# A change to a kernel

A Trainium2 kernel in raw Bass. Each change is traced through the code before it is run; then its result is given, and at the end why.

## The inputs

From the reference program:

~~~python
D_MODEL = 1024
BATCH = 1
SEQ = 512
DEPTH = 2
GRID_W = 64
CTX_LEN = 256
N_MIXERS = 2
N_FNET_LAYERS = (DEPTH + 1) // 2
N_RWKV_LAYERS = DEPTH // 2
N_VRES_LAYERS = N_RWKV_LAYERS - 1
FNET_GROUPS = 4
FNET_GROUP_DIM = D_MODEL // FNET_GROUPS
HEAD_SIZE = 64
N_HEADS = D_MODEL // HEAD_SIZE
D_DECAY_LORA = 64
D_AAA_LORA = 64
D_MV_LORA = 32
D_GATE_LORA = 128
N_DIRS = 2
N_EXPERTS = 16
D_EXPERT = 1024
CAPACITY_FACTOR = 2
NORM_EPS = 1e-6
LNX_EPS = 64e-5
CHUNK = 128
D_MIX = D_MODEL
GMLP_HEADS = 4
GMLP_HEAD_DIM = 64
GMLP_W = GMLP_HEADS * GMLP_HEAD_DIM
SSD_HEADS = 6
SSD_HEAD_DIM = 64
SSD_W = SSD_HEADS * SSD_HEAD_DIM
SSD_GROUPS = 2
SSD_STATE = 64
SSD_CONV = 4
SSD_XBC = SSD_W + 2 * SSD_GROUPS * SSD_STATE
MLA_HEADS = 6
MLA_NOPE = 64
MLA_ROPE = 32
MLA_V = 64
MLA_W = MLA_HEADS * MLA_V
MLA_Q_RANK = 384
MLA_KV_RANK = 256
ROPE_BASE = 10000.0
D_FF = 4 * D_MODEL
EPS = 1e-6
IN_WIDTHS = (2 * GMLP_W, SSD_W, SSD_XBC, SSD_HEADS, MLA_Q_RANK, MLA_KV_RANK, MLA_ROPE)
def setup_inputs(seed=0):
    out = dict(first_inputs(seed))
    for name, value in second_inputs(seed + 1).items():
        if name != "x":
            out[name + "_2"] = value
    return out
def setup_inputs(seed=0):
    import zlib
    import numpy as np
    out = dict(_drawn_inputs(seed))
    spreads = {}
    factors = {'ada_b': 3.055,
     'fnet_bo': 8.0,
     'rw_w1': 3.51,
     'rw_w2': 3.481,
     'rw_lnx_b': 8.0,
     'gmlp_v_norm_g_2': 8.0,
     'gmlp_b_s_2': 8.0,
     'ssd_conv_b_2': 2.832,
     'ssd_norm_g_2': 4.084,
     'mla_q_norm_g_2': 8.0,
     'mla_kv_norm_g_2': 8.0,
     'final_norm_g_2': 2.816}
    for name, (base, spread) in spreads.items():
        noise = np.random.default_rng([zlib.crc32(name.encode()), seed]).standard_normal(out[name].shape)
        drawn = base * np.exp(spread * noise) if base else spread * noise
        out[name] = __import__('jax').numpy.asarray(drawn.astype(out[name].dtype))
    for name, factor in factors.items():
        out[name] = (out[name] * factor).astype(out[name].dtype)
    return out
~~~

## The kernel

This version passes the check below. Parts that the changes do not touch are left out, as marked.

~~~python
import math
from contextlib import ExitStack
import numpy as np
import concourse.bass as bass
from concourse import mybir
F32 = mybir.dt.float32
F32R = mybir.dt.float32r
ALU = mybir.AluOpType
ACT = mybir.ActivationFunctionType
AX = mybir.AxisListType.X
P = 128
D = 1024
KT = D // P
TX, TC = 512, 256
TA = TX + TC
# ... lines 16 to 32 left out
    off, at = 0, {}
# ... lines 34 to 38 left out
        at[name] = off
# ... lines 40 to 117 left out
def tile_shape(name, src):
    if src is None:
        return None
    if name[:4] == "ada.":
        return D, 256
# ... lines 123 to 125 left out
def build(nc, a, out, table):
    marks = {}
    ctx = ExitStack()
    with ctx:
        def sb(name, shape):
            return ctx.enter_context(nc.sbuf_tensor(name, shape, F32))
        def semaphore(name):
# ... lines 133 to 137 left out
        X, X_r = both("X", [P, KT, TA])
        H, H_r = both("H", [P, KT, TA])
# ... lines 140 to 146 left out
        eps = sb("eps", [P, 4])
# ... lines 148 to 153 left out
        ps = ctx.enter_context(nc.psum_tensor("ps", [P, 8, 512], F32))
        dram = {s: nc.dram_tensor(f"st_{s}", (P, KT, TA), F32).ap() for s in STREAMS}
        values_dram = nc.dram_tensor("st_v", (TA, D), F32).ap()
        def S(off, *dims, of=scr):
            n = int(np.prod(dims))
            assert off + n <= SCRW, (off, dims)
            t = of[:, off:off + n]
            if len(dims) == 2:
                return t.rearrange("p (a b) -> p a b", b=dims[1])
            if len(dims) == 3:
                return t.rearrange("p (a b c) -> p a b c", b=dims[1], c=dims[2])
            if len(dims) == 4:
                return t.rearrange("p (a b c d) -> p a b c d", b=dims[1], c=dims[2], d=dims[3])
            return t
        sems = {
            "T": semaphore("tensor_done"), "V": semaphore("vector_done"),
            "A": semaphore("scalar_done"), "G": semaphore("pool_done"),
            "const": semaphore("constants_loaded"), "out": semaphore("output_stored"),
        }
        for i in range(NSLOT):
            sems[f"slot{i}"] = semaphore(f"weight_slot_{i}_loaded")
        for i in range(5):
            sems[f"st{i}"] = semaphore(f"stage_tile_{i}_stored_by_pool")
            sems[f"sa{i}"] = semaphore(f"stage_tile_{i}_stored_by_scalar")
        for i in range(4):
            sems[f"sg{i}"] = semaphore(f"gate_tile_{i}_stored")
        sems["wkvc"] = semaphore("scan_constants_loaded")
        for i in range(2, 7):
            sems[f"x{i}"] = semaphore(f"early_expert_weight_{i}_loaded")
        for i in range(2):
            sems[f"ld{i}"] = semaphore(f"chunk_buffer_{i}_loaded")
            for n in range(2):
                sems[f"lv{i}{n}"] = semaphore(f"values_{i}_{n}_loaded")
                sems[f"lf{i + 2 * n}"] = semaphore(f"first_values_{i + 2 * n}_loaded")
        for m in range(KT):
            sems[f"pk{m}"] = semaphore(f"bonus_operands_{m}_loaded")
            sems[f"pv{m}"] = semaphore(f"value_and_gate_{m}_loaded")
        sems["aux"] = semaphore("stage_constants_loaded")
        sems["dft"] = semaphore("dft_tables_loaded")
        tensor_done, vector_done, scalar_done, pool_done = (sems[e] for e in "TVAG")
        inputs_in, constants_in, output_out = sems["const"], sems["aux"], sems["out"]
        count = dict.fromkeys(sems, 0)
        waited = {}
        def did(e, ins, name=None, by=1):
            count[e] += by
            if name is not None:
                assert name not in marks, name
                marks[name] = (e, count[e])
        def at(step):
            e, v = table.get(step, ("T", 1)) if not table else table[step]
            return sems[e], v
        def later(eng, step):
            e, v = table.get(step, ("T", 1)) if not table else table[step]
            fresh = waited.get((eng.engine, e), 0) < v
            if fresh:
                waited[eng.engine, e] = v
            return fresh
        def own(eng, e):
            waited[eng.engine, e] = count[e]
            return sems[e], count[e]
# ... lines 214 to 235 left out
        def tile(eng, key):
            if later(eng, key):
                eng.wait_ge(*at(key))
            return ps[:, table["bank." + key][1] if table else 0, :]
# ... lines 240 to 243 left out
        when = {name: i for i, (name, _) in enumerate(plan)}
        place, before, taken = {}, {}, [(-1, None)] * NSLOT
# ... lines 246 to 271 left out
            did("V", dve.tensor_tensor(ring_r[:, s, 0:n], ring[:, s, 0:n], ring_r[:, place[name + ".hi"][0], 0:n].bitcast(F32),
                                       ALU.subtract).then_inc(vector_done, 1), "ws." + name)
# ... lines 274 to 290 left out
        def wkv_first_loads(sp):
# ... lines 292 to 316 left out
            for m in range(KT):
                if later(sp, f"go.{m}"):
                    sp.wait_ge(*at(f"go.{m}"))
                did(f"sg{m % 4}", sp.dma_start(*stored("g", m, m % 4, TX)).then_inc(sems[f"sg{m % 4}"], 16), f"s.g.{m}", by=16)
            for u, d, c, img, first in steps[1]:
                value_loads(sp, u, d, c)
        def wkv_loads(sp):
            for step in [f"s.{x}.{KT - 1}" for x in ("kk", "kka0", "kka1", "kd0", "kd1")]:
                if later(sp, step):
                    sp.wait_ge(*at(step))
            for m in range(4, KT):
                for step in (f"s.lw1.{m}", f"s.v.{m}", f"s.r.{m}", f"s.g.{m}"):
                    if later(sp, step):
                        sp.wait_ge(*at(step))
            steps = list(units())
            for n in range(1, len(steps)):
                for u, d, c, img, first in steps[n]:
                    if later(sp, f"til{u - 2}"):
                        sp.wait_ge(*at(f"til{u - 2}"))
                    for i, s, h in chunk_streams(d, img):
                        did(f"ld{d}", sp.dma_start(LD[h, d, i, :].rearrange("p (k t) -> p k t", t=CH),
                                                   dram[s][h, :, c * CH:c * CH + CH]).then_inc(sems[f"ld{d}"], 16), by=16)
                    marks[f"ld{u}"] = (f"ld{d}", count[f"ld{d}"])
                for u, d, c, img, first in steps[n] if n >= 2 else ():
                    if later(sp, f"Z{u - 4}.1"):
                        sp.wait_ge(*at(f"Z{u - 4}.1"))
                    value_loads(sp, u, d, c)
        def value_loads(eng, u, d, c):
            sem = f"lv{d}{u // 2 % 2}" if u >= 4 else f"lf{u}"
            for q in range(2):
                did(sem, eng.dma_start(SV[u // 2 % 2][d][q][rows(q), :, :],
                                       values_dram[c * CH:c * CH + CH, :].rearrange("t (j q f) -> t q j f", q=2, f=CH)[:, q]).then_inc(sems[sem], 16), by=16)
            marks[f"lv{u}"] = (sem, count[sem])
        V, A_, T_, G_ = "V", "A", "T", "G"
        def col(name, i):
            return vec[:, VEC[name] + i:VEC[name] + i + 1]
        NEXT = {"moe0": "n1", "post": "m1", "moe1": "n20", "wout0": "n30", "mlp0": "n21", "wout1": "n31", "mlp1": "end"}
        EARLY = ["m0"] + list(NEXT.values()) if STOP is None else list(NEXT.values())[:-1]
        def residual_scalar(act, tag, segs, norm, tiles=range(KT)):
            w = sum(s[1] for s in segs)
            if norm in SQUARES:
                for m in tiles:
                    if later(act, f"{tag}.x{m}"):
                        act.wait_ge(*at(f"{tag}.x{m}"))
                    for n, sq in enumerate(SQUARES[norm]):
                        scale = col("final_g", m) if n else 1.0
                        did(A_, act.activation(sq[:, m, :], X[:, m, 0:w], ACT.Square, scale=scale).then_inc(scalar_done, 1))
                    marks[f"{norm}.sq{m}"] = (A_, count[A_])
                    if norm in HIGH:
                        if later(act, f"{norm}.u{m}"):
                            act.wait_ge(*at(f"{norm}.u{m}"))
                        if norm[1] == "2":
                            slot_free(act, f"i{norm[2]}.hh.{m // 4}")
                        did(A_, act.activation(high_tile(norm, m), H[:, m, 0:TX], ACT.Copy).then_inc(scalar_done, 1), f"{HIGH[norm]}hh{m}")
                        if m in (4, 5):
                            if norm[1] == "2":
                                split_high(act, f"i{norm[2]}.cq.{m - 4}")
                            else:
                                high_weights(act, int(norm[2]), m - 4)
                return
            for m in tiles if norm in EARLY else ():
                if later(act, f"{tag}.x{m}"):
                    act.wait_ge(*at(f"{tag}.x{m}"))
                did(A_, act.activation(H[:, m, 0:w], X[:, m, 0:w], ACT.Square).then_inc(scalar_done, 1), f"{norm}.sq{m}")
        def norm_sum(dve, norm, k, w):
            if later(dve, f"{norm}.sq{k}"):
                dve.wait_ge(*at(f"{norm}.sq{k}"))
            if later(dve, f"{norm}.sq0"):
                dve.wait_ge(*at(f"{norm}.sq0"))
            if norm in SQUARES:
                for sq in SQUARES[norm]:
                    did(V, dve.tensor_tensor(sq[:, 0, :], sq[:, 0, :], sq[:, k, :], ALU.add).then_inc(vector_done, 1))
                dve.wait_ge(*own(dve, V))
                if k == KT - 1:
                    marks[f"{norm}.sum"] = (V, count[V])
                return
            did(V, dve.tensor_tensor(H[:, 0, 0:w], H[:, 0, 0:w], H[:, k, 0:w], ALU.add).then_inc(vector_done, 1))
            dve.wait_ge(*own(dve, V))
            if k == KT - 1:
                marks[f"{norm}.sum"] = (V, count[V])
        def squares_scalar(act, tag, segs):
            w = sum(s[1] for s in segs)
            for k in range(KT) if tag not in EARLY else ():
# ... lines 400 to 408 stand in the diff
                act.wait_ge(*at(f"adb.{ADA_BLOCKS * layer + 12 * n + 3}"))
            for k in range(KT):
                if later(act, f"{tag}.g{k}"):
                    act.wait_ge(*at(f"{tag}.g{k}"))
                for i, (s0, sn) in enumerate(segs):
                    did(A_, act.activation(H[:, k, s0:s0 + sn], H[:, k, s0:s0 + sn], ACT.Identity,
                                           bias=ada[:, layer, 24 * n + k, i:i + 1]).then_inc(scalar_done, 1))
                marks[f"{tag}.h{k}"] = (A_, count[A_])
                if behind:
                    behind(k)
        def norm_scalar(act, tag, segs, shift):
            squares_scalar(act, tag, segs)
            root_scalar(act, tag, segs)
            if shift:
                shift_scalar(act, tag, segs)
        def scaled_vector(dve, norm, m):
            dve.wait_ge(*own(dve, V))
            if norm in ADA_OF:
                layer, n = ADA_OF[norm]
                for i, (s0, sn) in enumerate(moe_segs(layer)):
                    did(V, dve.tensor_scalar(UM[layer][:, m, s0:s0 + sn], X[:, m, s0:s0 + sn], gsc[:, layer, n, m, i:i + 1], None, ALU.mult).then_inc(vector_done, 1))
                marks[f"{norm}.u{m}"] = (V, count[V])
                return
            l = int(norm[2])
            if norm == "n20":
                ins = dve.tensor_scalar(H[:, m, 0:TX], X[:, m, 0:TX], col("final_g", m), col("nmix", m), ALU.mult, ALU.mult)
            else:
                ins = dve.tensor_scalar(H[:, m, 0:TX], X[:, m, 0:TX], col("nmix" if norm == "n21" else "nmlp", 8 * l + m), None, ALU.mult)
            did(V, ins.then_inc(vector_done, 1), f"{norm}.u{m}")
        def low_vector(dve, norm, m):
            t0 = HIGH[norm]
            if later(dve, f"{t0}hh{m}"):
                dve.wait_ge(*at(f"{t0}hh{m}"))
            did(V, dve.tensor_tensor(H_r[:, m, 0:TX], H[:, m, 0:TX], high_tile(norm, m).bitcast(F32), ALU.subtract).then_inc(vector_done, 1), f"{t0}hl{m}")
        def sums_tensor(pe, norm):
            if later(pe, f"{norm}.sum"):
                pe.wait_ge(*at(f"{norm}.sum"))
            if norm in ADA_OF:
                for s0, sn in moe_segs(ADA_OF[norm][0]):
                    b = bank(pe, f"{norm}.ss{s0}")
                    did(T_, pe.matmul(b[:, 0:sn], ones[:, :], SQUARES[norm][0][:, 0, s0:s0 + sn], start=True, stop=True).then_inc(tensor_done, 1), f"{norm}.ss{s0}")
                return
            for n, sq in enumerate(SQUARES[norm]):
                b = bank(pe, f"{norm}.ss{n}")
                did(T_, pe.matmul(b, ones[:, :], sq[:, 0, :], start=True, stop=True).then_inc(tensor_done, 1), f"{norm}.ss{n}")
        def mean_vector(dve, norm, to, tmp=None):
            t = tile(dve, f"{norm}.ss0")
            if norm == "n20":
                did(V, dve.tensor_scalar(tmp, t, 1.0 / D, EPS, ALU.mult, ALU.add).then_inc(vector_done, 1), f"free.{norm}.ss0")
                t = tile(dve, f"{norm}.ss1")
                did(V, dve.tensor_scalar(to, t, 1.0 / D, None, ALU.mult).then_inc(vector_done, 1), f"free.{norm}.ss1")
                dve.wait_ge(*own(dve, V))
                did(V, dve.scalar_tensor_tensor(to, tmp, EPS, to, ALU.mult, ALU.add).then_inc(vector_done, 1))
            else:
# ... lines 463 to 468 stand in the diff
            for s0, sn in segs:
                b = bank(pe, f"{tag}.ss{s0}")
                did(T_, pe.matmul(b[:, 0:sn], ones[:, :], H[:, 0, s0:s0 + sn], start=True, stop=True).then_inc(tensor_done, 1), f"{tag}.ss{s0}")
        def norm_vector(dve, tag, segs, gain, shift):
            w = sum(s[1] for s in segs)
# ... lines 474 to 485 stand in the diff
                    did(V, dve.scalar_tensor_tensor(H[:, k, s0:s0 + sn], X[:, k, s0:s0 + sn], gain(i, k),
# ... lines 487 to 492 stand in the diff
                   "m0": (S(0, KT, TA),), "m1": (S(4096, KT, TX),)}
        UM = [S(6144, KT, TA), H]
        HIGH = {"n20": "n20.", "n21": "n21.", "n30": "i0.", "n31": "i1."}
        def high_tile(norm, m):
            if norm[1] == "3":
                return HHI[:, m, :]
            return ring_r[:, place[f"i{norm[2]}.hh.{m // 4}"][0], TX * (m % 4):TX * (m % 4) + TX]
        def three(pe, out, w, x, start, stop, rest=None):
            pe.matmul(out, w[1], x[0], start=start, stop=False)
            pe.matmul(rest or out, w[0], x[1], start=False, stop=False)
            return pe.matmul(out, w[0], x[0], start=False, stop=stop)
        AP_ = S(18432, 2, 256)
        ADA_OF = {"n0": (0, 0), "m0": (0, 1), "n1": (1, 0), "m1": (1, 1)}
        ada_bank = {}
        def ada_block(pe, b):
            if later(pe, "csil"):
                pe.wait_ge(*at("csil"))
            w = weight(pe, f"ada.{b}")
            ada_bank[b] = bank(pe, f"ad.{b}")
            for half in range(2):
                for c in range(4):
                    ins = pe.matmul(ada_bank[b][32 * c:32 * c + 32, 0:256], csil[:, 2 * c + half, :], w[:, 2 * c + half, :],
                                    start=half == 0, stop=half == 1)
            did(T_, ins.then_inc(tensor_done, 1), f"ad.{b}")
            marks[f"wf.ada.{b}"] = (T_, count[T_])
        def ada_turn(pe, b):
            if later(pe, f"adc.{b}"):
                pe.wait_ge(*at(f"adc.{b}"))
            for j in range(2):
                ins = pe.matmul(ada_bank[b][:, 256 + 2 * j:258 + 2 * j], AP_[:, b % 2, j * P:j * P + P],
                                vec[:, VEC["selc"]:VEC["selc"] + 2], start=True, stop=True)
            did(T_, ins.then_inc(tensor_done, 1), f"adt.{b}")
        def ada_tensor(pe, b, last=False):
            ada_block(pe, b)
            if b not in (ADA_HEAD[0], ADA_F1[0], ADA_TOPK[0], ADA_N1[0]):
                ada_turn(pe, b - 1)
            if last:
                ada_turn(pe, b)
        def ada_copy(act, b):
            if b >= 2:
                if later(act, f"adt.{b - 2}"):
                    act.wait_ge(*at(f"adt.{b - 2}"))
            t = tile(act, f"ad.{b}")
            did(A_, act.activation(AP_[:, b % 2, :], t[:, 0:256], ACT.Copy).then_inc(scalar_done, 1), f"adc.{b}")
        def ada_bias(act, b):
            t = tile(act, f"ad.{b}")
            if later(act, f"adt.{b}"):
                act.wait_ge(*at(f"adt.{b}"))
            layer, m = b // ADA_BLOCKS, 2 * (b % ADA_BLOCKS)
            for j in range(2):
                did(A_, act.activation(ada[:, layer, m + j, :], t[:, 256 + 2 * j:258 + 2 * j], ACT.Identity,
                                       bias=col("ada_b", 48 * layer + m + j)).then_inc(scalar_done, 1))
            marks[f"adb.{b}"] = marks[f"free.ad.{b}"] = (A_, count[A_])
        def ada_scalar(act, b, last=False):
            ada_copy(act, b)
            if b not in (ADA_HEAD[0], ADA_F1[0], ADA_TOPK[0], ADA_N1[0]):
                ada_bias(act, b - 1)
            if last:
                ada_bias(act, b)
        def gain_vector(dve, layer, n):
            if later(dve, f"adb.{ADA_BLOCKS * layer + 12 * n + 7}"):
                dve.wait_ge(*at(f"adb.{ADA_BLOCKS * layer + 12 * n + 7}"))
            sc = ada[:, layer, 24 * n + 8:24 * n + 16, :]
            g = vec[:, VEC["norm_g"] + 16 * layer + 8 * n:VEC["norm_g"] + 16 * layer + 8 * n + 8]
            did(V, dve.scalar_tensor_tensor(gsc[:, layer, n, :, :], sc, 1.0,
                                            g.unsqueeze(2).to_broadcast([P, KT, 2]), ALU.add, ALU.mult).then_inc(vector_done, 1))
        def gate_vector(dve, layer, n):
            if later(dve, f"adb.{ADA_BLOCKS * layer + 12 * n + 11}"):
                dve.wait_ge(*at(f"adb.{ADA_BLOCKS * layer + 12 * n + 11}"))
        def linear_tensor(pe, tag, wname, rhs, segs, ready, mtiles=8, kt=KT, between=None, behind=None):
            for m in range(mtiles):
                w = weight(pe, f"{wname}.{m // 2}")
                for s0, sn in segs:
                    b = bank(pe, f"{tag}.{m}.{s0}")
                    for k in range(kt):
                        if later(pe, ready(k)):
                            pe.wait_ge(*at(ready(k)))
# ... lines 570 to 578 left out
        def residual_vector(dve, tag, segs, gate=None, norm=None, tiles=range(KT), scale=None):
            w = sum(s[1] for s in segs)
            if gate is not None:
                gate_vector(dve, *gate)
            if norm in ADA_OF and norm in SQUARES:
                gain_vector(dve, *ADA_OF[norm])
                t = tile(dve, f"rb{ADA_OF[norm][0]}")
                did(V, dve.tensor_copy(RB, t[0:NE, 0:2]).then_inc(vector_done, 1), f"free.rb{ADA_OF[norm][0]}")
            for m in tiles:
                for i, (s0, sn) in enumerate(segs):
                    t = tile(dve, f"{tag}.{m}.{s0}")
                    x = X[:, m, s0:s0 + sn]
                    if scale is not None:
                        dve.wait_ge(*own(dve, V))
                        did(V, dve.tensor_tensor(scale[1], t, scale[0], ALU.mult).then_inc(vector_done, 1), f"free.{tag}.{m}.{s0}")
                        dve.wait_ge(*own(dve, V))
                        did(V, dve.tensor_tensor(x, scale[1], x, ALU.add).then_inc(vector_done, 1))
# ... lines 596 to 721 left out
        HT = S(0, 6, D)
        YSX = S(6144, 8, D)
        YSX_r = S(6144, 8, D, of=scr_r)
        YSC = S(14336, 4, D)
        GC = small[:, 160:172]
        YSC_r = S(14336, 4, D, of=scr_r)
        RHX = [S(off, 8, P, of=scr_r) for off in (19200, 20224, 21696)]
        RHC = [S(off, 4, P, of=scr_r) for off in (5120, 5632, 18432)]
        def YHI(j):
            if j in (1, 2):
                return X_r[:, 4 * j - 4:4 * j, TX:TA]
            if j in (3, 7):
                return H_r[:, 0:4, TX:TA] if j == 3 else H_r[:, 4:8, TX:TA]
            if j in (4, 5):
                t = ring_r[:, place["yh"][0], 1024 * (j - 4):1024 * (j - 3)]
            else:
                t = S(4096 if j == 0 else 5120, D, of=scr_r)
# ... lines 739 to 741 left out
        def gated_high(act, j):
# ... lines 743 to 755 left out
            did(A_, act.activation(YHI(j), quarters(YSX[:, j, :]), ACT.Copy, scale=GC[:, j:j + 1]).then_inc(scalar_done, 1), f"yh.{j}")
# ... lines 757 to 787 left out
        GM_r = S(19200, 6, 256, of=scr_r)
        HTL = S(0, 6, D, of=scr_r)
        HTH = [[S(10240 + D * tt if tt < 4 else 16384 + D * (tt - 4), D, of=scr_r) for tt in range(6)],
               [S(14336 + D * tt, D, of=scr_r) for tt in range(4)]]
        WORK = scr[0:NE, 19200:19200 + TA]
        AT = scr[0:NE, 20736:20736 + TA]
        AFF = S(21504, 6, NE)
        POST = S(21600, 6, NE)
        HDX = S(21696, 512)
        HIX = S(22208, 4, P)
        MX = S(22720, 8)
        M8 = scr[0:NE, 22728:22736]
        RANK = scr[0:NE, 19200 + TA:19200 + 2 * TA]
        POSM = scr[32:32 + NE, 20736:20736 + TA]
        SMX = S(0, 8, TX)
        SMX_r = S(0, 8, TX, of=scr_r)
        SMC_r = S(4096, 4, TC, of=scr_r)
        AB = S(5120, 2, 512)
        sel = S(19200, 12, P)
        def XS(q):
            return H[:, :, :].rearrange("p k t -> p (k t)")[:, 3072 * q:3072 * q + 3072].rearrange(
                "p (k e c) -> p k e c", k=KT, c=96)
        def moe_segs(i):
            return SEGS if i == 0 else XSEG
        FACTOR = 1.0
        z_banks = {}
        RSC, RB = small[:, 144:150], small[0:NE, 152:154]
        LZ = scr[0:NE, 19200 + TA:19200 + 2 * TA]
        def router_begin(pe, i):
            w = weight(pe, f"router{i}")
            if later(pe, f"adb.{ADA_BLOCKS * i + 15}"):
                pe.wait_ge(*at(f"adb.{ADA_BLOCKS * i + 15}"))
            b = bank(pe, f"rb{i}")
            for k in range(KT):
                ins = pe.matmul(b[0:NE, 0:2], w[:, k, :], ada[:, i, 24 + k, :], start=k == 0, stop=k == KT - 1)
            did(T_, ins.then_inc(tensor_done, 1), f"rb{i}")
            for s0, sn in moe_segs(i):
                z_banks[i, s0] = bank(pe, f"z{i}.{s0}")
                pinned.add((nbank[0] - 1) % 8)
        def router_part(pe, i, k):
            w = weight(pe, f"router{i}")
            if later(pe, f"m{i}.u{k}"):
                pe.wait_ge(*at(f"m{i}.u{k}"))
            for s0, sn in moe_segs(i):
                ins = pe.matmul(z_banks[i, s0][0:NE, 0:sn], w[:, k, :], UM[i][:, k, s0:s0 + sn], start=k == 0, stop=k == KT - 1)
                if k == KT - 1:
                    did(T_, ins.then_inc(tensor_done, 1), f"z{i}.{s0}")
                    marks[f"wf.router{i}"] = (T_, count[T_])
        def router_tensor(pe, i):
            router_part(pe, i, KT - 1)
            if i == 0:
                ada_tensor(pe, ADA_M0[0])
            sums_tensor(pe, f"m{i}")
            for b in range(ADA_M0[0] + 1, ADA_M0[1]) if i == 0 else ():
                ada_tensor(pe, b, b == ADA_M0[1] - 1)
            if later(pe, f"rs{i}"):
                pe.wait_ge(*at(f"rs{i}"))
            ntt = 6 if i == 0 else 4
            b = bank(pe, f"rc{i}")
            for tt in range(ntt):
                ins = pe.matmul(b[:, tt:tt + 1], small_rs[0:1, tt * P:tt * P + P], ones[0:1, 0:1], start=True, stop=True)
            did(T_, ins.then_inc(tensor_done, 1), f"rc{i}")
            if later(pe, f"lz{i}"):
                pe.wait_ge(*at(f"lz{i}"))
            b = bank(pe, f"rt{i}")
            for tt in range(ntt):
                ins = pe.transpose(b[:, tt * NE:tt * NE + NE], LZ[:, tt * P:tt * P + P], ident[0:NE, 0:NE])
            did(T_, ins.then_inc(tensor_done, 1), f"rt{i}")
            pinned.clear()
        def router_scalar(act, i):
            ntt = 6 if i == 0 else 4
            if i == 0:
                ada_scalar(act, ADA_M0[0])
            root_scalar(act, f"m{i}", moe_segs(i))
            for b in range(ADA_M0[0] + 1, ADA_M0[1]) if i == 0 else ():
                ada_scalar(act, b, b == ADA_M0[1] - 1)
            t = tile(act, f"rc{i}")
# ... lines 865 to 875 stand in the diff
                did(V, dve.scalar_tensor_tensor(LZ[:, s0:s0 + sn], t[0:NE, 0:sn], FACTOR, small_rs[0:NE, s0:s0 + sn],
                                                ALU.mult, ALU.mult).then_inc(vector_done, 1), f"free.z{i}.{s0}")
            dve.wait_ge(*own(dve, V))
            for n, (s0, sn) in enumerate(moe_segs(i)):
                did(V, dve.tensor_scalar(LZ[:, s0:s0 + sn], LZ[:, s0:s0 + sn], RB[:, n:n + 1], None, ALU.add).then_inc(vector_done, 1), f"lz{i}" if n == len(moe_segs(i)) - 1 else None)
        def experts_tensor(pe, i, gather, spread):
            def product(nm, e, stat_x, stat_c):
                bx = bank(pe, f"{nm}x{i}.{e}")
                bc = bank(pe, f"{nm}c{i}.{e}") if i == 0 else None
                for half in range(2):
                    ks = range(4 * half, 4 * half + 4)
                    for k in ks:
                        if nm != "d":
                            if later(pe, f"free.xs{i}.{e // 4}.{k}"):
                                pe.wait_ge(*at(f"free.xs{i}.{e // 4}.{k}"))
                        for n in range(2):
                            w = weight(pe, f"w{nm}{i}.{e}.{half}.{n}")
                            ins = pe.matmul(bx[64 * n:64 * n + 64, :], stat_x(k), w[:, k % 4, :], start=k == 0, stop=k == KT - 1)
                    for k in ks if i == 0 else ():
                        for n in range(4):
                            w = weight(pe, f"w{nm}{i}.{e}.{half}.{n // 2}")
                            o = 256 * (n % 2)
                            ins = pe.matmul(bc[32 * n:32 * n + 32, 0:256], stat_c(k), w[:, k % 4, o:o + 256],
                                            start=k == 0, stop=k == KT - 1)
                    if half == 0:
                        did(T_, ins.then_inc(tensor_done, 1))
                        for n in range(2):
                            marks[f"wf.w{nm}{i}.{e}.0.{n}"] = (T_, count[T_])
                did(T_, ins.then_inc(tensor_done, 1), f"{nm}x{i}.{e}")
                marks[f"{nm}c{i}.{e}"] = (T_, count[T_])
                for n in range(2):
                    marks[f"wf.w{nm}{i}.{e}.1.{n}"] = (T_, count[T_])
            def turn(e):
                if later(pe, f"hd{i}.{e}"):
                    pe.wait_ge(*at(f"hd{i}.{e}"))
                b = bank(pe, f"hx{i}.{e}")
                for f in range(4):
                    ins = pe.transpose(b[:, f * P:f * P + P], HDX[:, f * P:f * P + P], ident[:, :])
                did(T_, ins.then_inc(tensor_done, 1), f"hx{i}.{e}")
                if i == 0:
                    b = bank(pe, f"hc{i}.{e}")
                    for f in range(2):
                        ins = pe.transpose(b[:, f * P:f * P + P], HDC[:, f * P:f * P + P], ident[:, :])
                    did(T_, ins.then_inc(tensor_done, 1), f"hc{i}.{e}")
            def second(e):
                if later(pe, f"hi{i}.{e}"):
                    pe.wait_ge(*at(f"hi{i}.{e}"))
                product("d", e, lambda f: HIX[:, f % 4, 64 * (f // 4):64 * (f // 4) + 64],
                        lambda f: HIC[:, f % 2, 32 * (f // 2):32 * (f // 2) + 32])
            for e in range(NE):
                xs = XS((e // 4) % 2)
                def first(nm):
                    product(nm, e, lambda k: xs[:, k, e % 4, 0:64], lambda k: xs[:, k, e % 4, 64:96])
                if e:
                    turn(e - 1)
                first("g")
                if e:
                    second(e - 1)
                first("u")
                if e % 4 == 0 and e < 12:
                    gather(e // 4 + 1)
                if e >= 12:
                    spread(e - 12)
            turn(NE - 1)
            second(NE - 1)
        def experts_scalar(act, i, spread):
            def turned(e):
                t = tile(act, f"hx{i}.{e}")
                if e:
                    if later(act, f"dx{i}.{e - 1}"):
                        act.wait_ge(*at(f"dx{i}.{e - 1}"))
                did(A_, act.activation(HIX[:, :, :].rearrange("p f c -> p (f c)"), t, ACT.Copy).then_inc(scalar_done, 1), f"free.hx{i}.{e}")
                if i == 0:
                    t = tile(act, f"hc{i}.{e}")
                    did(A_, act.activation(HIC[:, :, :].rearrange("p f c -> p (f c)"), t[:, 0:256], ACT.Copy).then_inc(scalar_done, 1), f"free.hc{i}.{e}")
                marks[f"hi{i}.{e}"] = (A_, count[A_])
# ... lines 952 to 1012 left out
        def moe_tensor(pe, i):
            segs = moe_segs(i)
            ntt = 6 if i == 0 else 4
            for tt in range(ntt):
                if tt == 2:
                    if later(pe, f"aff{i}"):
                        pe.wait_ge(*at(f"aff{i}"))
                    for n, (s0, sn) in enumerate(segs):
# ... lines 1021 to 1091 left out
        def moe_scalar(act, i):
# ... lines 1093 to 1096 left out
            for tt in range(ntt):
                if tt == 2:
                    for s0, sn in moe_segs(i):
                        t = tile(act, f"at{i}.{s0}")
                        did(A_, act.activation(AT[:, s0:s0 + sn], t[0:NE, 0:sn], ACT.Copy).then_inc(scalar_done, 1), f"free.at{i}.{s0}")
                for half in range(2):
                    t = tile(act, f"ht{i}.{tt}.{half}")
                    did(A_, act.activation(HT[:, tt, 512 * half:512 * half + 512], t, ACT.Identity, scale=RSC[:, tt:tt + 1]).then_inc(scalar_done, 1), f"free.ht{i}.{tt}.{half}")
# ... lines 1105 to 1133 left out
        def moe_vector(dve, i):
            segs = moe_segs(i)
            ntt = 6 if i == 0 else 4
            w = TA if i == 0 else TX
# ... lines 1138 to 1147 left out
            did(V, dve.reciprocal(MX[:, 0:ntt], MX[:, 0:ntt]).then_inc(vector_done, 1))
# ... lines 1149 to 1151 left out
            for s0, sn in segs:
# ... lines 1153 to 1163 left out
            for s0, sn in segs:
# ... lines 1165 to 1210 left out
            if i == 1:
                residual_vector(dve, "mo1", segs, (1, 1), NEXT["moe1"])
# ... lines 1213 to 1219 left out
            for m in range(KT):
                residual_vector(dve, "mo0", segs, (0, 1), NEXT["moe0"], (m,))
# ... lines 1222 to 1233 left out
        XX = S(0, KT, TA)
        XJ = S(6144, KT, TA)
        ST = [S(12288 + TA * n, TA) for n in range(10)]
        LH = S(12288 + 10 * TA, 2, TA)
        SQ, RN, AS0, AS1 = ST[5], ST[6], ST[8], ST[9]
        KS = [ST[7], S(12288 + 12 * TA, TA)]
# ... lines 1240 to 1244 left out
        def rw_tensor(pe):
# ... lines 1246 to 1306 left out
            for n in range(4):
                w = weight(pe, f"wv.{n}")
                for tt in range(TA // P):
# ... lines 1310 to 1330 left out
        def rw_vector(dve):
# ... lines 1332 to 1335 left out
            for k in range(KT):
# ... lines 1337 to 1355 left out
                else:
                    sub(k, TX, TC - 1, TX + 1)
                    neg(XX[:, k, TA - 1:TA], H[:, k, TA - 1:TA])
            dve.wait_ge(*own(dve, V))
            def mix(n):
# ... lines 1361 to 1365 left out
                w = TX if j in (0, 5) else TA
# ... lines 1367 to 1431 left out
        def rw_scalar(act):
            def store_decay(n):
# ... lines 1434 to 1436 left out
                did(f"sa{n % 4}", act.dma_start(*stored(f"lw{d}", m, n % 4, TA)).then_inc(sems[f"sa{n % 4}"], 16), f"s.lw{d}.{m}", by=16)
            def store_keys(m):
                if later(act, f"kout.{m}"):
                    act.wait_ge(*at(f"kout.{m}"))
                for s, stream in enumerate(("kk", "kka0", "kka1", "kd0", "kd1")):
                    did(f"sa{s}", act.dma_start(*stored(stream, m, s, TA)).then_inc(sems[f"sa{s}"], 16), f"s.{stream}.{m}", by=16)
            def lora(tag, row, func, segs):
                for s0, sn in segs:
# ... lines 1445 to 1447 left out
            for d in range(2):
                for m in range(KT):
# ... lines 1450 to 1454 left out
                    for s0, sn in SEGS:
                        t = tile(act, f"zw{d}.{m}.{s0}")
                        did(A_, act.activation(ST[s][:, s0:s0 + sn], t[:, 0:sn], ACT.Sigmoid, bias=col("w0", 8 * d + m)).then_inc(scalar_done, 1), f"free.zw{d}.{m}.{s0}")
# ... lines 1458 to 1461 left out
            for m in range(KT):
# ... lines 1463 to 1470 left out
                if m:
                    for step in [f"kn.{m - 1}.{s0}" for s0, _ in SEGS]:
                        if later(act, step):
                            act.wait_ge(*at(step))
                did(A_, act.activation(SQ, KS[m % 2], ACT.Square, scale=col("kk", m)).then_inc(scalar_done, 1), f"ksq.{m}")
                if m:
                    store_keys(m - 1)
                for d, AS in ((0, AS0), (1, AS1)):
                    for s0, sn in SEGS:
                        t = tile(act, f"a{d}.{m}.{s0}")
                        did(A_, act.activation(AS[:, s0:s0 + sn], t[:, 0:sn], ACT.Sigmoid, bias=col("a0", 8 * d + m)).then_inc(scalar_done, 1), f"free.a{d}.{m}.{s0}")
                marks[f"as.{m}"] = (A_, count[A_])
                for s0, sn in SEGS:
                    t = tile(act, f"kn.{m}.{s0}")
                    did(A_, act.activation(RN[:, s0:s0 + sn], t[:, 0:sn], ACT.Abs_reciprocal_sqrt, bias=eps[:, 2:3]).then_inc(scalar_done, 1), f"free.kn.{m}.{s0}")
# ... lines 1486 to 1520 left out
        def rw_pool(pool):
# ... lines 1522 to 1525 left out
            for n in range(1, 2 * KT, 2):
                d, m = divmod(n, KT)
                store(f"lw{d}", m, n % 4, TA, f"lw{d}.{m}")
            def store_values(m):
# ... lines 1530 to 1532 left out
                did(f"st{m % 4}", pool.dma_start(values_dram.rearrange("(t p) f -> p t f", p=P)[:, 3 * h:3 * h + 3, 256 * n:256 * n + 256],
                                                 ST[m % 4][:, 0:TA].rearrange("p (t f) -> p t f", f=256)).then_inc(sems[f"st{m % 4}"], 16), f"s.v.{m}", by=16)
# ... lines 1535 to 1559 left out
        off = 12288 + 4 * TA
# ... lines 1561 to 1565 left out
        EN, CS = (take_scr(512) for _ in range(2))
        EPX = [take_scr(KT, CH + 1) for _ in range(2)]
        EP = [EPX[0][:, :, 1:CH + 1], EPX[1][:, :, 0:CH]]
        EM = [EPX[0][:, :, 0:CH], EPX[1][:, :, 1:CH + 1]]
        BK = [take_scr(KT, 2, CH) for _ in range(2)]
        MD = take_scr(2, 128)
        PT = take_scr(4, 8)
        assert off <= 12288 + 10 * TA
        off = 12288 + 10 * TA
        ZS = [take_scr(8, CH) for _ in range(2)]
        off = 12288 + 12 * TA
# ... lines 1577 to 1580 left out
        SV_ = [take_scr(8, CH) for _ in range(6)]
        AR = [[X[:, :, TX + 128 * d:TX + 128 * d + 128].rearrange("p k (s t) -> p k s t", s=2) for d in range(2)],
              [take_scr(KT, 2, CH) for _ in range(2)]]
# ... lines 1584 to 1590 left out
        SC = [[held(d, 0, NE, 128) for d in range(2)], [take_scr(NE, 128) for _ in range(2)]]
        assert off == 12288 + 4 * TA
# ... lines 1593 to 1631 left out
        def chunk_exps(act, u, d, c, img, first):
# ... lines 1633 to 1638 left out
            did(A_, act.activation(EN, CS, ACT.Exp, scale=-1.0).then_inc(scalar_done, 1), f"exps{u}")
# ... lines 1640 to 2026 left out
        def post_scalar(act):
# ... lines 2028 to 2040 left out
            for m in range(KT):
# ... lines 2042 to 2045 left out
                did(A_, act.activation(POT[m % 2], t, ACT.Abs_reciprocal_sqrt, bias=eps[:, 1:2], scale=1.0 / 64).then_inc(scalar_done, 1), f"free.va.{m}")
# ... lines 2047 to 2232 left out
        def mla_scalar(act, l):
            t0 = f"i{l}."
            def root(nm, n, c):
                if later(act, f"{t0}m{nm}"):
                    act.wait_ge(*at(f"{t0}m{nm}"))
                did(A_, act.activation(RC[:, c, :], RC[:, c, :], ACT.Abs_reciprocal_sqrt, scale=1.0 / n).then_inc(scalar_done, 1), f"{t0}r{nm}")
            hk = f"n2{l}"
            if later(act, f"{hk}.sum"):
                act.wait_ge(*at(f"{hk}.sum"))
            split_high(act, f"{t0}ckv")
            for nm, n, o in (("cq", 3, CQ), ("ckv", 2, CKV)):
                for m in range(n):
                    if nm == "ckv" and m == 1:
                        root("cq", 384, 0)
# ... lines 2247 to 2252 left out
            if later(act, f"{hk}.mean"):
                act.wait_ge(*at(f"{hk}.mean"))
            did(A_, act.activation(RMS, MEAN, ACT.Abs_reciprocal_sqrt).then_inc(scalar_done, 1))
            did(A_, act.activation(RMSH, halves(MEAN), ACT.Abs_reciprocal_sqrt).then_inc(scalar_done, 1))
            if l == 0:
                did(A_, act.activation(RMS1, MEAN1, ACT.Abs_reciprocal_sqrt).then_inc(scalar_done, 1))
            marks[f"{hk}.rms"] = (A_, count[A_])
            root("ckv", 256, 1)
# ... lines 2261 to 2276 left out
            def soft(n):
# ... lines 2278 to 2285 left out
                did(A_, act.activation(PB[:, n % 2, 0:w], t[:, 0:w], ACT.Exp, bias=AST[:, 1, n:n + 1], scale=SCALE,
# ... lines 2287 to 2301 left out
        def mla_vector(dve, l):
# ... lines 2303 to 2361 left out
            def norm(n):
# ... lines 2363 to 2366 left out
                did(V, dve.reciprocal(AST[:, 3, n:n + 1], AST[:, 2, n:n + 1]).then_inc(vector_done, 1))
# ... lines 2368 to 2381 left out
        XC, HC = X[:, :, TX:TA], H[:, :, TX:TA]
# ... lines 2383 to 2389 left out
        def mix_high(k):
# ... lines 2391 to 2393 left out
            return t[:, 2 * n:2 * n + 2, TX:TA]
# ... lines 2395 to 2561 left out
        def mix_scalar(act, l):
# ... lines 2563 to 2565 left out
            did(A_, act.activation(DTB[1], DTB[1], ACT.Exp, scale=-1.0).then_inc(scalar_done, 1))
            act.wait_ge(*own(act, A_))
            did(A_, act.activation(DTB[1], DTB[1], ACT.Ln, bias=1.0).then_inc(scalar_done, 1))
# ... lines 2569 to 2571 left out
            for m in range(5):
                if later(act, f"free.{t0}xbc{m}"):
                    act.wait_ge(*at(f"free.{t0}xbc{m}"))
                did(A_, act.activation(XBC[:, m, :], TB[:, m % 2, :], ACT.Identity, scale=col("convw", 20 * l + 15 + m),
                                       bias=col("convb", 5 * l + m)).then_inc(scalar_done, 1), f"{t0}cl{m}")
# ... lines 2577 to 2584 left out
            for tt in range(4):
                t = tile(act, f"{t0}gv{tt}")
                did(A_, act.activation(VG[:, tt, :], t[:, 0:256], ACT.Gelu_apprx_tanh, scale=RSC[:, tt:tt + 1]).then_inc(scalar_done, 1), f"free.{t0}gv{tt}")
# ... lines 2588 to 2590 left out
            did(A_, act.activation(VS[:, 1, :], VS[:, 0, :], ACT.Abs_reciprocal_sqrt, bias=eps[:, 0:1], scale=1.0 / 256).then_inc(scalar_done, 1), f"{t0}vsq")
# ... lines 2592 to 2624 left out
            for g in range(2):
                t = tile(act, f"{t0}sg{g}")
                did(A_, act.activation(RG[:, g, :], t, ACT.Abs_reciprocal_sqrt, bias=eps[:, 0:1], scale=1.0 / 192).then_inc(scalar_done, 1), f"free.{t0}sg{g}")
# ... lines 2628 to 2632 left out
        def mix_vector(dve, l):
# ... lines 2634 to 2783 left out
            for g in range(2):
                if later(dve, f"free.{t0}sg{g}"):
                    dve.wait_ge(*at(f"free.{t0}sg{g}"))
# ... lines 2787 to 2802 left out
        def low_tile(f):
# ... lines 2804 to 2806 left out
            return t[:, 2 * (f % 4):2 * (f % 4) + 2, TX:TA]
# ... lines 2808 to 2871 left out
        def mlp_scalar(act, l):
            t0 = f"i{l}."
            slots = mlp_slots(l)
            if later(act, f"n3{l}.sum"):
                act.wait_ge(*at(f"n3{l}.sum"))
# ... lines 2877 to 2895 left out
        def mlp_vector(dve, l):
# ... lines 2897 to 2900 left out
            did(V, dve.reciprocal(MSQ, MSQ).then_inc(vector_done, 1))
# ... lines 2902 to 2928 left out
        def _(sp):
# ... lines 2930 to 2937 left out
            load(X[:, :, TX:TA], a["ctxT"].rearrange("(k p) t -> p k t", p=P), "c")
# ... lines 2939 to 2978 left out
        def _(pe):
# ... lines 2980 to 3019 left out
        def _(dve):
            did(V, dve.memset(csil[:, :, :], 0.0).then_inc(vector_done, 1))
            did(V, dve.memset(ones[:, :], 1.0).then_inc(vector_done, 1))
            did(V, dve.memset(eps[:, 0:1], 1e-6).then_inc(vector_done, 1))
            did(V, dve.memset(eps[:, 1:2], 64e-5).then_inc(vector_done, 1))
            did(V, dve.memset(eps[:, 2:3], 1e-12).then_inc(vector_done, 1), "eps")
# ... lines 3026 to 3028 left out
            for st in stages():
                if st in ("n0", "n1"):
                    norm_vector(dve, st, SEGS, again(ADA_OF[st]), True)
                elif st in ("m0", "m1"):
                    router_vector(dve, int(st[1]))
                elif st == "end":
                    if STOP is None:
                        norm_vector(dve, st, XSEG, vgain("fin2", 0), False)
                    else:
                        if later(dve, "end.sq7"):
                            dve.wait_ge(*at("end.sq7"))
                        did(V, dve.tensor_copy(small[:, 0:1], small[:, 1:2]).then_inc(vector_done, 1), "end.sum")
# ... lines 3041 to 3066 left out
        def _(act):
            if later(act, "const"):
                act.wait_ge(*at("const"))
            if later(act, "eps"):
                act.wait_ge(*at("eps"))
# ... lines 3072 to 3113 left out
        def _(pool):
# ... lines 3115 to 3142 left out
    cs, sn = dft(256)
    c["dftC"] = np.concatenate([cs[:, 0:129], sn[:, 1:128]], 1)
    c["dftTc"] = np.concatenate([cs, -sn], 1)
    cs, sn = dft(TX)
# ... lines 3147 to 3179 left out
def layout(x):
    c = constants()
    n = {k: np.asarray(v) for k, v in x.items()}
    parts = {
        "norm_g": feature_cols(n["norm_g"].reshape(4, D)), "fnet_bo": feature_cols(n["fnet_bo"]),
        "mix": feature_cols(n["rw_mix"][0]), "w0": feature_cols(n["rw_w0"][0]), "a0": feature_cols(n["rw_a0"][0]),
        "kk": feature_cols(n["rw_kk"]), "ka": feature_cols(n["rw_ka"]), "rk": feature_cols(n["rw_rk"].reshape(1, D)),
# ... lines 3187 to 3201 left out
    krcat = np.zeros((2, D, P), np.float32)
    krcat[:, :, 0:6], krcat[:, :, 64:96] = w_in[:, :, 1536:1542], kr
    krcat[:, :, 96:112], krcat[:, :, 112:128] = kr[:, :, 16:], kr[:, :, :16]
    arrays = {
        "vecs": vecs, "xT": n["x"][0].T, "ctxT": n["ctx"][0].T,
        "w1cat": n["rw_w1"][0].transpose(1, 0, 2).reshape(D, P), "a1cat": n["rw_a1"][0].transpose(1, 0, 2).reshape(D, P),
        "w2cat": n["rw_w2"][0].reshape(P, D), "a2cat": n["rw_a2"][0].reshape(P, D),
# ... lines 3209 to 3224 left out
def kernel(**inputs):
# ... lines 3226 to 3229 left out
    for _ in range(2):
# ... lines 3231 to 3233 left out
        out = nc.dram_tensor("outT", (D, TX), F32, kind="ExternalOutput").ap()
# ... lines 3235 to 3237 left out
~~~

## The check

Each version is built for the chip and then run in the instruction-level simulator with its race detector on. The run must end, and the outputs must be finite and agree with the reference within bounds. A version can fail by a data race, a semaphore race, a deadlock, NaN or inf, wrong values, a read of memory that it has not written, or a refusal by the build. The simulator fills memory that was never written with NaN and refuses most reads of bytes that still belong to an earlier tile.

## Change 1, to the kernel above

~~~diff
--- before.py
+++ after.py
@@ -400,9 +400,13 @@
                 did(A_, act.activation(H[:, k, 0:w], X[:, k, 0:w], ACT.Square).then_inc(scalar_done, 1), f"{tag}.sq{k}")
         def root_scalar(act, tag, segs):
             rs = small_rs
-            for s0, sn in segs:
+            for s0, sn in segs if tag in ADA_OF else ():
+                if later(act, f"free.{tag}.ss{s0}"):
+                    act.wait_ge(*at(f"free.{tag}.ss{s0}"))
+                did(A_, act.activation(rs[:, s0:s0 + sn], NEWTON[:, 0, s0:s0 + sn], ACT.Abs_reciprocal_sqrt).then_inc(scalar_done, 1), f"root.{tag}.{s0}")
+            for s0, sn in segs if tag not in ADA_OF else ():
                 t = tile(act, f"{tag}.ss{s0}")
-                did(A_, act.activation(rs[:, s0:s0 + sn], t[:, 0:sn], ACT.Sqrt if tag in ADA_OF else ACT.Abs_reciprocal_sqrt, bias=eps[:, 0:1], scale=1.0 / D).then_inc(scalar_done, 1), f"free.{tag}.ss{s0}")
+                did(A_, act.activation(rs[:, s0:s0 + sn], t[:, 0:sn], ACT.Abs_reciprocal_sqrt, bias=eps[:, 0:1], scale=1.0 / D).then_inc(scalar_done, 1), f"free.{tag}.ss{s0}")
         def shift_scalar(act, tag, segs, behind=None):
             layer, n = ADA_OF[tag]
             if later(act, f"adb.{ADA_BLOCKS * layer + 12 * n + 3}"):
@@ -463,6 +467,19 @@
                 did(V, dve.tensor_scalar(to, t, 1.0 / D, EPS, ALU.mult, ALU.add).then_inc(vector_done, 1), f"free.{norm}.ss0")
             marks[f"{norm}.mean"] = (V, count[V])
             dve.wait_ge(*own(dve, V))
+        def newton_root(dve, tag, segs):
+            for s0, sn in segs:
+                t = tile(dve, f"{tag}.ss{s0}")
+                did(V, dve.tensor_scalar(NEWTON[:, 0, s0:s0 + sn], t[:, 0:sn], 1.0 / D, 1e-6, ALU.mult, ALU.add).then_inc(vector_done, 1), f"free.{tag}.ss{s0}")
+            for s0, sn in segs:
+                if later(dve, f"root.{tag}.{s0}"):
+                    dve.wait_ge(*at(f"root.{tag}.{s0}"))
+                mean, step, root = NEWTON[:, 0, s0:s0 + sn], NEWTON[:, 1, s0:s0 + sn], small_rs[:, s0:s0 + sn]
+                did(V, dve.scalar_tensor_tensor(step, mean, -0.5, root, ALU.mult, ALU.mult).then_inc(vector_done, 1))
+                dve.wait_ge(*own(dve, V))
+                did(V, dve.tensor_tensor(step, step, root, ALU.mult).then_inc(vector_done, 1))
+                dve.wait_ge(*own(dve, V))
+                did(V, dve.scalar_tensor_tensor(root, step, 1.5, root, ALU.add, ALU.mult).then_inc(vector_done, 1))
         def norm_tensor(pe, tag, segs):
             if later(pe, f"{tag}.sum"):
                 pe.wait_ge(*at(f"{tag}.sum"))
@@ -474,12 +491,12 @@
             rs = small_rs
             for k in range(1, KT) if tag not in EARLY else ():
                 norm_sum(dve, tag, k, w)
-            for step in [f"free.{tag}.ss{s0}" for s0, _ in segs]:
-                if later(dve, step):
-                    dve.wait_ge(*at(step))
             if tag in ADA_OF:
-                did(V, dve.reciprocal(rs[:, 0:w], rs[:, 0:w]).then_inc(vector_done, 1))
+                newton_root(dve, tag, segs)
                 gain_vector(dve, *ADA_OF[tag])
+            for s0, _ in segs if tag not in ADA_OF else ():
+                if later(dve, f"free.{tag}.ss{s0}"):
+                    dve.wait_ge(*at(f"free.{tag}.ss{s0}"))
             dve.wait_ge(*own(dve, V))
             for k in range(KT):
                 for i, (s0, sn) in enumerate(segs):
@@ -487,6 +504,7 @@
                                                     rs[:, s0:s0 + sn], ALU.mult, ALU.mult).then_inc(vector_done, 1))
                 marks[f"{tag}.{'g' if shift else 'h'}{k}"] = (V, count[V])
         small_rs = S(SCRW - TA, TA)
+        NEWTON = S(TA, 2, TA)
         EPS = 1e-6
         SQUARES = {"n20": (S(14336, KT, TX), S(18432, KT, TX)), "n21": (S(8192, KT, TX),),
                    "n30": (S(17408, KT, TX),), "n31": (S(17408, KT, TX),),
@@ -865,11 +883,8 @@
             did(A_, act.activation(RSC[:, 0:ntt], t[:, 0:ntt], ACT.Copy, scale=FACTOR).then_inc(scalar_done, 1), f"free.rc{i}")
             act.wait_ge(*own(act, A_))
         def router_vector(dve, i):
-            for s0, sn in moe_segs(i):
-                if later(dve, f"free.m{i}.ss{s0}"):
-                    dve.wait_ge(*at(f"free.m{i}.ss{s0}"))
-            w = sum(sg[1] for sg in moe_segs(i))
-            did(V, dve.reciprocal(small_rs[:, 0:w], small_rs[:, 0:w]).then_inc(vector_done, 1), f"rs{i}")
+            newton_root(dve, f"m{i}", moe_segs(i))
+            marks[f"rs{i}"] = (V, count[V])
             dve.wait_ge(*own(dve, V))
             for s0, sn in moe_segs(i):
                 t = tile(dve, f"z{i}.{s0}")
~~~

### Trace

1. The diff, hunk by hunk.
 - `root_scalar`: for tags in `ADA_OF` (n0, m0, n1, m1), ScalarE reads `NEWTON[:, 0, ...]` instead of the PSUM bank `{tag}.ss{s0}`, waits on `free.{tag}.ss{s0}`, writes `small_rs` and marks `root.{tag}.{s0}`. Other tags keep the PSUM read.
 - `newton_root`: new VectorE routine. It reads the ss banks, writes `NEWTON[:, 0]`, marks `free.{tag}.ss{s0}`, waits on `root...`, then updates `NEWTON[:, 1]` and `small_rs`.
 - `norm_vector`: the waits on `free...ss` move to the non-`ADA_OF` branch, and the reciprocal becomes `newton_root`.
 - `NEWTON = S(TA, 2, TA)`: scratch floats 768 to 2304.
 - `router_vector`: waits and reciprocal removed, `newton_root` added, `rs{i}` set through `marks`.

2. Names. The build runs twice (`for _ in range(2)`), and `later` and `at` accept absent names only while `table` is empty. Are all awaited names marked exactly once? `free.{tag}.ss{s0}` is marked by `newton_root` for `ADA_OF` tags and by `root_scalar` for the others. `mean_vector` marks that pattern only for the `n2`/`n3` norms. `root.m0.0`, `root.m0.<second start>` and their counterparts are marked once per segment. `rs{i}` is `(V, count[V])` after the last Newton instruction. `NEWTON` is bound later in `build` than the functions that use it, but they read it only when called. No name is missing or doubled in the printed lines.

3. Handshake, first segment of a two-segment tag. VectorE waits on the ss bank and writes mean + 1e-6 to `NEWTON[:, 0, s0:s0+sn]`, raising V to some v1; it does the second segment at v2. Only then does it wait on ScalarE. ScalarE waits V >= v1, writes the first part of `small_rs`, waits V >= v2, writes the second. VectorE waits for `root.{tag}.{s0}` and computes. Could this be circular? Both means are issued before the first `root` wait, so ScalarE's wait needs nothing behind that wait. For m1 there is one segment, and the same order holds.

4. Other work around that handshake, as a deadlock question.
 - m0: PE issues `ada_tensor(pe, ADA_M0[0])`, then `sums_tensor`, then further ada blocks, then waits on `rs0`. ScalarE has `ada_scalar(ADA_M0[0])` before the root and the other ada blocks after it. The first ada block is ahead of the sums on PE, so ScalarE reaches the root; later PE banks can be freed once VectorE has taken the sums and ScalarE moves on.
 - VectorE's `gain_vector` for m0 is in `residual_vector`, before `newton_root`, needing earlier ada blocks.
 - n0 and n1: `gain_vector` follows `newton_root`, as it followed the reciprocal. ScalarE's new dependency is on the mean write, which precedes `gain_vector`. `shift_scalar` needs `{tag}.g{k}` after it.
 No cycle appears.

5. Same-engine read after write on VectorE. The Trainium skill's Vector engine page says the DRAIN does not make this safe without a semaphore, so each link is checked.
 - The mean is written at v1 and read by the first `scalar_tensor_tensor`. Between them VectorE waits for a ScalarE increment that itself followed V >= v1, so the write is complete.
 - `step` is written, then `dve.wait_ge(*own(dve, V))`, then read and overwritten in place, then another own wait, then read with `root`.
 - The final `root` update has no wait inside the loop. The next segment touches other columns. After the loop, `router_vector` calls `own` directly, and `norm_vector` calls `own` after `gain_vector`, before the gain loop reads `rs`.
 Can `later` suppress a needed wait? It does so only when that engine already waited for an equal or larger value of the same semaphore. The links hold.

6. `small_rs` across engines. ScalarE writes it after VectorE has consumed the PE sum; formerly it followed the PE sum alone, so the order is stronger. VectorE reads it after `root...`. PE's `rc{i}` transposing matmuls read `small_rs[0:1, ...]` after `rs{i}`, the final V count. Reaching that count needs every earlier VectorE increment, so both segments are finished.

7. PSUM. The ss banks are read by VectorE, one PSUM tensor input in each `tensor_scalar`, fp32, with an SBUF output. That is legal. The free mark is on the reading instruction, so a later `bank` user waits for VectorE instead of ScalarE. ScalarE no longer touches those banks for these tags, so no two readers meet there.

8. `NEWTON` against m0. Squares are `S(0, KT, TA)`: tile 0 at 0 to 768, tile 1 at 768 to 1536, tile 2 at 1536 to 2304. So the new buffer lies exactly on squares 1 and 2. Are they still live? `norm_sum` adds tile k into tile 0 with an own wait after each add, and `m0.sum` is marked at k = 7. PE waits on it, multiplies `[:, 0, ...]`, and VectorE writes `NEWTON` only after that. Tiles 1 and 2 are dead by then, and tile 0, which PE reads, is not touched. `UM[0]` begins at 6144, well clear.

9. `NEWTON` against m1. Squares occupy 4096 to 8192 and `UM[1]` is `H`; neither meets 768 to 2304. Next comes `HT = S(0, 6, D)`, whose tiles 0 to 2 overlap. ScalarE writes them after `router_scalar`, which takes `rc{i}`; PE issued that after `rs{i}`, after all Newton reads. This covers m0 and m1 alike.

10. `NEWTON` against n1. `SMX` at 0 to 4096 belongs to the preceding expert stage, read by PE for its residual output. The n1 sum depends on the squares of all residual tiles, so those matmuls are over when ss is read. `XX = S(0, KT, TA)` comes next, written by VectorE after the own wait that closes Newton. Closed for the printed users.

11. `NEWTON` against n0. The squares are in `H`. Whether the Fourier tables or anything prefetched at the start occupies scratch 768 to 2304 is decided in left-out lines. The printed lines show only that m0's squares reuse 0 to 6144 during that stage's output residual; they show no early writer of that range.

12. Values and operands. With y near 1/sqrt(m), the code forms -0.5·m·y, multiplies by y, then (step + 1.5)·y: the Newton step y(1.5 - 0.5·m·y²). `small_rs` now holds the reciprocal root itself, so removing the reciprocal is consistent, and epsilon is applied once in the mean. The ScalarE call without bias has the form of the `RMS` calls. All new SBUF operands span the same 128 partitions, so no start-quadrant mismatch arises. Both bounds `off + n` are far below the scratch end.

13. Weighing. No fault is met in the printed lines. The riskiest new access is the `NEWTON` write over m0's squares 1 and 2; it is closed by PE's wait on `m0.sum` before the ss bank that VectorE must take. The remaining doubt is the unseen use of low scratch during n0. The forecast is that the version passes.

Verdict before the run: it passes the check (chance of passing: 78 in 100).

### Result

The version passed the check. It also gave the right result on a Trainium2 chip.

## Why change 1 passed

A near version failed with a data race:

~~~text
PsumBankConflict: PSUM bank conflict (core 0): Activation READ(ps) and the earlier DVE READ(ps) both use PSUM bank 4, partitions 0-31, and nothing orders them: the earlier instruction is DVE instruction #14 and engine Activation is only synchronized with DVE instructions through #13.
[cut]
~~~

From that version to this one:

~~~diff
--- before.py
+++ after.py
@@ -401,7 +401,11 @@
         def root_scalar(act, tag, segs):
             rs = small_rs
-            for s0, sn in segs:
+            for s0, sn in segs if tag in ADA_OF else ():
+                if later(act, f"free.{tag}.ss{s0}"):
+                    act.wait_ge(*at(f"free.{tag}.ss{s0}"))
+                did(A_, act.activation(rs[:, s0:s0 + sn], NEWTON[:, 0, s0:s0 + sn], ACT.Abs_reciprocal_sqrt).then_inc(scalar_done, 1), f"root.{tag}.{s0}")
+            for s0, sn in segs if tag not in ADA_OF else ():
                 t = tile(act, f"{tag}.ss{s0}")
-                did(A_, act.activation(rs[:, s0:s0 + sn], t[:, 0:sn], ACT.Abs_reciprocal_sqrt, bias=eps[:, 0:1], scale=1.0 / D).then_inc(scalar_done, 1), f"{'root' if tag in ADA_OF else 'free'}.{tag}.ss{s0}")
+                did(A_, act.activation(rs[:, s0:s0 + sn], t[:, 0:sn], ACT.Abs_reciprocal_sqrt, bias=eps[:, 0:1], scale=1.0 / D).then_inc(scalar_done, 1), f"free.{tag}.ss{s0}")
         def shift_scalar(act, tag, segs, behind=None):
             layer, n = ADA_OF[tag]
@@ -465,21 +469,16 @@
             dve.wait_ge(*own(dve, V))
         def newton_root(dve, tag, segs):
-            w = sum(sn for _, sn in segs)
-            mean, step = NEWTON[:, 0, 0:w], NEWTON[:, 1, 0:w]
             for s0, sn in segs:
                 t = tile(dve, f"{tag}.ss{s0}")
-                did(V, dve.tensor_scalar(NEWTON[:, 0, s0:s0 + sn], t[:, 0:sn], 1.0 / D, 1e-6, ALU.mult, ALU.add).then_inc(vector_done, 1), f"mean.{tag}.{s0}")
+                did(V, dve.tensor_scalar(NEWTON[:, 0, s0:s0 + sn], t[:, 0:sn], 1.0 / D, 1e-6, ALU.mult, ALU.add).then_inc(vector_done, 1), f"free.{tag}.ss{s0}")
             for s0, sn in segs:
-                if later(dve, f"root.{tag}.ss{s0}"):
-                    dve.wait_ge(*at(f"root.{tag}.ss{s0}"))
-            root = small_rs[:, 0:w]
-            dve.wait_ge(*own(dve, V))
-            did(V, dve.scalar_tensor_tensor(step, mean, -0.5, root, ALU.mult, ALU.mult).then_inc(vector_done, 1))
-            dve.wait_ge(*own(dve, V))
-            for s0, _ in segs:
-                marks[f"free.{tag}.ss{s0}"] = (V, count[V])
-            did(V, dve.tensor_tensor(step, step, root, ALU.mult).then_inc(vector_done, 1))
-            dve.wait_ge(*own(dve, V))
-            did(V, dve.scalar_tensor_tensor(root, step, 1.5, root, ALU.add, ALU.mult).then_inc(vector_done, 1))
+                if later(dve, f"root.{tag}.{s0}"):
+                    dve.wait_ge(*at(f"root.{tag}.{s0}"))
+                mean, step, root = NEWTON[:, 0, s0:s0 + sn], NEWTON[:, 1, s0:s0 + sn], small_rs[:, s0:s0 + sn]
+                did(V, dve.scalar_tensor_tensor(step, mean, -0.5, root, ALU.mult, ALU.mult).then_inc(vector_done, 1))
+                dve.wait_ge(*own(dve, V))
+                did(V, dve.tensor_tensor(step, step, root, ALU.mult).then_inc(vector_done, 1))
+                dve.wait_ge(*own(dve, V))
+                did(V, dve.scalar_tensor_tensor(root, step, 1.5, root, ALU.add, ALU.mult).then_inc(vector_done, 1))
         def norm_tensor(pe, tag, segs):
             if later(pe, f"{tag}.sum"):
~~~

The place most open to failure is the PSUM bank `{tag}.ss{s0}`. Both ScalarE and VectorE now need the mean of squares, and two engines reading one bank and quadrant need an order between them.

In this version VectorE alone reads the bank, in `did(V, dve.tensor_scalar(NEWTON[:, 0, s0:s0 + sn], t[:, 0:sn], 1.0 / D, 1e-6, ...`. That instruction marks `free.{tag}.ss{s0}`. ScalarE waits on that mark in `root_scalar` and reads `NEWTON[:, 0, s0:s0 + sn]` from SBUF.

In the near version ScalarE read `t[:, 0:sn]` from the same bank for these tags. VectorE's `tensor_scalar` read it too, under the mark `mean.{tag}.{s0}`, which no printed line awaits. Both engines had waited for the matmul, and nothing ordered one after the other. The message says exactly this: Activation READ and DVE READ on bank 4, with Activation synchronized with DVE only through #13 while the read is #14. The pair is likely the two ss reads of the first such norm, since the message prints no step name.

The rule is in the message and in the Trainium skill's PSUM page: ScalarE and VectorE reads of one bank and quadrant at once raise `PSUM_COLLISION`, reads against reads included. On a chip the near version was not run.

The trace in hindsight. The forecast was right. Step 7 decided it: "ScalarE no longer touches those banks for these tags, so no two readers meet there"; steps 3 and 5 add the handshake and the waits inside the Newton step.

Step 6's "transposing matmuls" is right in effect: `pe.matmul` of `small_rs[0:1, ...]` with `ones[0:1, 0:1]` turns a row into a column, though it is not a `pe.transpose`. The order it claims stands. Step 12's "Both bounds" is loose: the diff adds one buffer, `NEWTON`, which ends at 2304, while `small_rs` ends at `SCRW` itself, as before.

The ranges recount: 768 to 2304 for `NEWTON`, squares 1 and 2 of m0 exactly beneath, m1's squares 4096 to 8192.

Step 11 rested on left-out lines for n0, and step 4's absence of a cycle partly did; the passing run settles both for the checked program.

To carry over. When a change makes a second engine need a value in a PSUM bank, check that the two engines' accesses to the same bank and quadrant are ordered even if both only read, or that one engine reads it and hands an SBUF copy on behind an awaited mark.
